# Start-up of the first block: which queue loads the activations and the rope table, an early ScalarE activation, and the order of VectorE's first rest and square steps

A Trainium2 kernel in raw Bass, reviewed for correctness before it was run.

## The reference

~~~python
import jax, jax.numpy as jnp
from jax import lax
import numpy as np
D_MODEL = 1024
BATCH = 1
SEQ = 512
DEPTH = 2
HEAD_DIM = 64
ROPE_THETA = 10000.0
EPS = 1e-6
NEG_INF = -1e30
Q_BLOCK = 128
MLA_HEADS = 8
MLA_Q_RANK = 256
MLA_KV_RANK = 128
MLA_NOPE_DIM = 64
MLA_ROPE_DIM = 32
MLA_V_DIM = 64
DIL_PATTERNS = ((128, 1), (512, 4), (2048, 16))
DIL_HEADS_PER_GROUP = 4
DIL_HEADS = DIL_HEADS_PER_GROUP * len(DIL_PATTERNS)
BAND_BLOCK = 128
NA_HEADS = 8
NA_KH = 8
NA_KW = 16
GRID_W = 64
N_BRANCH = 3
D_FF = -(-(8 * D_MODEL) // (3 * 256)) * 256
A_COLS = MLA_Q_RANK + MLA_KV_RANK + MLA_ROPE_DIM
B_COLS = 3 * DIL_HEADS * HEAD_DIM
C_COLS = 3 * NA_HEADS * HEAD_DIM
G_COLS = N_BRANCH * D_MODEL
IN_COLS = A_COLS + B_COLS + C_COLS + G_COLS
IN_SPLITS = (MLA_Q_RANK, MLA_Q_RANK + MLA_KV_RANK, A_COLS, A_COLS + B_COLS, A_COLS + B_COLS + C_COLS)
A_OUT = MLA_HEADS * MLA_V_DIM
B_OUT = DIL_HEADS_PER_GROUP * HEAD_DIM
C_OUT = NA_HEADS * HEAD_DIM
def rms_norm(x, g):
    xf = x.astype(jnp.float32)
    y = xf * lax.rsqrt(jnp.mean(xf * xf, axis=-1, keepdims=True) + EPS)
    return (y * g.astype(jnp.float32)).astype(x.dtype)
def rope_tables(seq_len, dim):
    pos = jnp.arange(seq_len, dtype=jnp.float32)
    inv = jnp.power(ROPE_THETA, -jnp.arange(0, dim, 2, dtype=jnp.float32) / dim)
    ang = pos[:, None] * inv[None, :]
    return jnp.cos(ang), jnp.sin(ang)
def apply_rope(x, cos, sin):
    xf = x.astype(jnp.float32)
    x1, x2 = jnp.split(xf, 2, axis=-1)
    return jnp.concatenate([x1 * cos - x2 * sin, x2 * cos + x1 * sin], axis=-1).astype(x.dtype)
def mla_mixer(c_q, c_kv, k_rope, g_q, g_kv, w_uq, w_ukv):
    B, S = c_q.shape[0], c_q.shape[1]
    q = (rms_norm(c_q, g_q) @ w_uq).reshape(B, S, MLA_HEADS, MLA_NOPE_DIM + MLA_ROPE_DIM)
    kv = (rms_norm(c_kv, g_kv) @ w_ukv).reshape(B, S, MLA_HEADS, MLA_NOPE_DIM + MLA_V_DIM)
    cos, sin = rope_tables(S, MLA_ROPE_DIM)
    q_nope = q[..., :MLA_NOPE_DIM]
    q_rope = apply_rope(q[..., MLA_NOPE_DIM:], cos[:, None], sin[:, None])
    k_nope, v = kv[..., :MLA_NOPE_DIM], kv[..., MLA_NOPE_DIM:]
    k_rope = apply_rope(k_rope, cos, sin)
    scale = (MLA_NOPE_DIM + MLA_ROPE_DIM) ** -0.5
    nb = S // Q_BLOCK
    def to_blocks(t):
        return t.reshape(B, nb, Q_BLOCK, *t.shape[2:]).swapaxes(0, 1)
    def attend(blk):
        qn, qr = blk
        s = (jnp.einsum('bqhd,bkhd->bhqk', qn, k_nope, preferred_element_type=jnp.float32)
             + jnp.einsum('bqhr,bkr->bhqk', qr, k_rope, preferred_element_type=jnp.float32)) * scale
        p = jax.nn.softmax(s, axis=-1).astype(v.dtype)
        return jnp.einsum('bhqk,bkhd->bqhd', p, v)
    o = lax.map(attend, (to_blocks(q_nope), to_blocks(q_rope)))
    return o.swapaxes(0, 1).reshape(B, S, A_OUT)
def banded_attention(q, k, v, radius):
    N, L, H, D = q.shape
    nb = -(-L // BAND_BLOCK)
    Lp = nb * BAND_BLOCK
    kw = BAND_BLOCK + 2 * radius
    qb = jnp.pad(q, ((0, 0), (0, Lp - L), (0, 0), (0, 0))).reshape(N, nb, BAND_BLOCK, H, D)
    pad_k = ((0, 0), (radius, Lp - L + radius), (0, 0), (0, 0))
    idx = jnp.arange(nb)[:, None] * BAND_BLOCK + jnp.arange(kw)[None, :]
    kb = jnp.pad(k, pad_k)[:, idx]
    vb = jnp.pad(v, pad_k)[:, idx]
    s = jnp.einsum('ncqhd,nckhd->nchqk', qb, kb, preferred_element_type=jnp.float32) * (D ** -0.5)
    qpos = jnp.arange(nb)[:, None] * BAND_BLOCK + jnp.arange(BAND_BLOCK)[None, :]
    kpos = (idx - radius)[:, None, :]
    mask = (jnp.abs(qpos[:, :, None] - kpos) <= radius) & (kpos >= 0) & (kpos < L)
    s = jnp.where(mask[None, :, None], s, NEG_INF)
    m = jnp.max(s, axis=-1, keepdims=True)
    e = jnp.exp(s - m)
    den = jnp.sum(e, axis=-1, keepdims=True)
    p = (e / den).astype(v.dtype)
    lse = (m + jnp.log(den))[..., 0]
    o = jnp.einsum('nchqk,nckhd->ncqhd', p, vb).reshape(N, Lp, H, D)[:, :L]
    lse = lse.transpose(0, 1, 3, 2).reshape(N, Lp, H)[:, :L]
    return o, lse
def dilated_mixer(q, k, v):
    B, S = q.shape[0], q.shape[1]
    H, D = DIL_HEADS_PER_GROUP, HEAD_DIM
    outs, lses = [], []
    for g, (window, dilation) in enumerate(DIL_PATTERNS):
        hs = slice(g * H, (g + 1) * H)
        L = S // dilation
        def split(t):
            return t[:, :, hs].reshape(B, L, dilation, H, D).swapaxes(1, 2).reshape(B * dilation, L, H, D)
        o, lse = banded_attention(split(q), split(k), split(v), window // (2 * dilation))
        outs.append(o.reshape(B, dilation, L, H, D).swapaxes(1, 2).reshape(B, S, H, D))
        lses.append(lse.reshape(B, dilation, L, H).swapaxes(1, 2).reshape(B, S, H))
    alpha = jax.nn.softmax(jnp.stack(lses), axis=0).astype(q.dtype)
    o = jnp.einsum('gbsh,gbshd->bshd', alpha, jnp.stack(outs))
    return o.reshape(B, S, B_OUT)
def neighbourhood_mixer(q, k, v, rpb):
    B, S, H, D = q.shape
    rows = S // GRID_W
    kh = min(NA_KH, rows)
    r = jnp.arange(rows)
    c = jnp.arange(GRID_W)
    rs = jnp.clip(r - kh // 2, 0, rows - kh)
    cs = jnp.clip(c - NA_KW // 2, 0, GRID_W - NA_KW)
    key_cols = cs[:, None] + jnp.arange(NA_KW)[None, :]
    dc = key_cols - c[:, None] + (NA_KW - 1)
    scale = D ** -0.5
    def attend_row(inp):
        q_row, r0, r_i = inp
        key_rows = r0 + jnp.arange(kh)
        idx = key_rows[None, :, None] * GRID_W + key_cols[:, None, :]
        kg = k[:, idx].reshape(B, GRID_W, kh * NA_KW, H, D)
        vg = v[:, idx].reshape(B, GRID_W, kh * NA_KW, H, D)
        dr = key_rows - r_i + (NA_KH - 1)
        bias = rpb[:, dr[None, :, None], dc[:, None, :]].reshape(H, GRID_W, kh * NA_KW)
        s = jnp.einsum('bchd,bcnhd->bhcn', q_row, kg, preferred_element_type=jnp.float32) * scale
        s = s + bias.astype(jnp.float32)[None]
        p = jax.nn.softmax(s, axis=-1).astype(v.dtype)
        return jnp.einsum('bhcn,bcnhd->bchd', p, vg)
    q_rows = q.reshape(B, rows, GRID_W, H, D).swapaxes(0, 1)
    o = lax.map(attend_row, (q_rows, rs, r))
    return o.swapaxes(0, 1).reshape(B, S, C_OUT)
def first_inputs(seed: int = 0) -> dict:
    key = jax.random.key(seed)
    ks = jax.random.split(key, 17)
    def normal(k, shape, fan_in):
        return jax.random.normal(k, shape, jnp.float32) * (fan_in ** -0.5)
    def gain(k, shape):
        return 1.0 + 0.01 * jax.random.normal(k, shape, jnp.float32)
    return {
        'x': jax.random.normal(ks[0], (BATCH, SEQ, D_MODEL), jnp.float32),
        'w_in': normal(ks[1], (DEPTH, D_MODEL, IN_COLS), D_MODEL),
        'g_mix': gain(ks[2], (DEPTH, D_MODEL)),
        'g_q': gain(ks[3], (DEPTH, MLA_Q_RANK)),
        'g_kv': gain(ks[4], (DEPTH, MLA_KV_RANK)),
        'w_uq': normal(ks[5], (DEPTH, MLA_Q_RANK, MLA_HEADS * (MLA_NOPE_DIM + MLA_ROPE_DIM)), MLA_Q_RANK),
        'w_ukv': normal(ks[6], (DEPTH, MLA_KV_RANK, MLA_HEADS * (MLA_NOPE_DIM + MLA_V_DIM)), MLA_KV_RANK),
        'rpb': 0.1 * jax.random.normal(ks[7], (DEPTH, NA_HEADS, 2 * NA_KH - 1, 2 * NA_KW - 1), jnp.float32),
        'w_pa': normal(ks[8], (DEPTH, A_OUT, D_MODEL), A_OUT),
        'w_pb': normal(ks[9], (DEPTH, B_OUT, D_MODEL), B_OUT),
        'w_pc': normal(ks[10], (DEPTH, C_OUT, D_MODEL), C_OUT),
        'w_o': normal(ks[11], (DEPTH, D_MODEL, D_MODEL), D_MODEL),
        'g_ffn': gain(ks[12], (DEPTH, D_MODEL)),
        'w1': normal(ks[13], (DEPTH, D_MODEL, D_FF), D_MODEL),
        'w3': normal(ks[14], (DEPTH, D_MODEL, D_FF), D_MODEL),
        'w2': normal(ks[15], (DEPTH, D_FF, D_MODEL), D_FF),
        'g_final': gain(ks[16], (D_MODEL,)),
    }
def first_block(x, w_in, g_mix, g_q, g_kv, w_uq, w_ukv, rpb, w_pa, w_pb, w_pc, w_o, g_ffn, w1, w3, w2, g_final):
    B, S = x.shape[0], x.shape[1]
    cos_b, sin_b = rope_tables(S, HEAD_DIM)
    for l in range(DEPTH):
        h = rms_norm(x, g_mix[l])
        proj = h @ w_in[l]
        c_q, c_kv, k_r, qkv_b, qkv_c, gate_logits = jnp.split(proj, IN_SPLITS, axis=-1)
        y_a = mla_mixer(c_q, c_kv, k_r, g_q[l], g_kv[l], w_uq[l], w_ukv[l])
        qkv_b = qkv_b.reshape(B, S, 3, DIL_HEADS, HEAD_DIM)
        q_b = apply_rope(qkv_b[:, :, 0], cos_b[:, None], sin_b[:, None])
        k_b = apply_rope(qkv_b[:, :, 1], cos_b[:, None], sin_b[:, None])
        y_b = dilated_mixer(q_b, k_b, qkv_b[:, :, 2])
        qkv_c = qkv_c.reshape(B, S, 3, NA_HEADS, HEAD_DIM)
        y_c = neighbourhood_mixer(qkv_c[:, :, 0], qkv_c[:, :, 1], qkv_c[:, :, 2], rpb[l])
        gates = jax.nn.sigmoid(gate_logits.astype(jnp.float32)).astype(x.dtype).reshape(B, S, N_BRANCH, D_MODEL)
        merged = (gates[:, :, 0] * (y_a @ w_pa[l])
                  + gates[:, :, 1] * (y_b @ w_pb[l])
                  + gates[:, :, 2] * (y_c @ w_pc[l]))
        x = x + merged @ w_o[l]
        h = rms_norm(x, g_ffn[l])
        x = x + (jax.nn.silu(h @ w1[l]) * (h @ w3[l])) @ w2[l]
    return rms_norm(x, g_final)
ATTN_W = D_MODEL // 2
N_Q_HEADS = ATTN_W // HEAD_DIM
N_KV_HEADS = N_Q_HEADS // 4
GQA_GROUP = N_Q_HEADS // N_KV_HEADS
KV_W = N_KV_HEADS * HEAD_DIM
CONV_W = D_MODEL // 4
CONV_HEADS = CONV_W // HEAD_DIM
CONV_K = 3
FFT_W = D_MODEL // 4
FFT_GROUP_DIM = 64
FFT_GROUPS = FFT_W // FFT_GROUP_DIM
MIX_W = ATTN_W + CONV_W + FFT_W
IN_SIZES = (ATTN_W, KV_W, KV_W, ATTN_W, CONV_W, CONV_W, CONV_W, CONV_W, FFT_W, FFT_W)
IN_W = sum(IN_SIZES)
ROPE_HALF = HEAD_DIM // 2
RMS_EPS = 1e-6
LN_EPS = 1e-5
DEEPNORM_ALPHA = (2 * DEPTH) ** 0.25
DEEPNORM_BETA = (8 * DEPTH) ** -0.25
ADA_SCALE = 0.1
def _layer_norm(x, eps):
    xf = x.astype(jnp.float32)
    mu = jnp.mean(xf, axis=-1, keepdims=True)
    xc = xf - mu
    var = jnp.mean(xc * xc, axis=-1, keepdims=True)
    return (xc * lax.rsqrt(var + eps)).astype(x.dtype)
def _rms_norm(x, gain):
    xf = x.astype(jnp.float32)
    y = xf * lax.rsqrt(jnp.mean(xf * xf, axis=-1, keepdims=True) + RMS_EPS)
    return (y * gain.astype(jnp.float32)).astype(x.dtype)
def _axial_angles(seq_len):
    rows = seq_len // GRID_W
    row_pos = jnp.repeat(jnp.arange(rows, dtype=jnp.float32), GRID_W)
    col_pos = jnp.tile(jnp.arange(GRID_W, dtype=jnp.float32), rows)
    inv_freq = 1.0 / (ROPE_THETA ** (jnp.arange(0, ROPE_HALF, 2, dtype=jnp.float32) / ROPE_HALF))
    return row_pos[:, None] * inv_freq, col_pos[:, None] * inv_freq
def _rope_half(x, ang):
    cos = jnp.cos(ang)[:, None, :].astype(x.dtype)
    sin = jnp.sin(ang)[:, None, :].astype(x.dtype)
    x1, x2 = jnp.split(x, 2, axis=-1)
    return jnp.concatenate([x1 * cos - x2 * sin, x2 * cos + x1 * sin], axis=-1)
def _axial_rope(x, row_ang, col_ang):
    xr, xc = jnp.split(x, 2, axis=-1)
    return jnp.concatenate([_rope_half(xr, row_ang), _rope_half(xc, col_ang)], axis=-1)
def _attention(q, k, v):
    b, s = q.shape[0], q.shape[1]
    nb = s // Q_BLOCK
    scale = HEAD_DIM ** -0.5
    qg = q.reshape(b, nb, Q_BLOCK, N_KV_HEADS, GQA_GROUP, HEAD_DIM).transpose(1, 0, 2, 3, 4, 5)
    def block(qb):
        scores = jnp.einsum('bqkgd,bskd->bkgqs', qb, k,
                            preferred_element_type=jnp.float32) * scale
        p = jax.nn.softmax(scores, axis=-1).astype(v.dtype)
        return jnp.einsum('bkgqs,bskd->bqkgd', p, v)
    o = lax.map(block, qg)
    return o.transpose(1, 0, 2, 3, 4, 5).reshape(b, s, ATTN_W)
def _short_conv(u, w):
    s = u.shape[1]
    pad = CONV_K // 2
    up = jnp.pad(u, ((0, 0), (pad, pad), (0, 0)))
    return sum(up[:, j:j + s, :] * w[j] for j in range(CONV_K))
def _fourier(u, f_mix):
    b, s = u.shape[0], u.shape[1]
    ug = u.reshape(b, s, FFT_GROUPS, FFT_GROUP_DIM).astype(jnp.float32)
    f = jnp.fft.fft2(ug, axes=(1, 3), norm='ortho').real.astype(u.dtype)
    f = jnp.einsum('bsgc,gcd->bsgd', f, f_mix)
    return f.reshape(b, s, FFT_W)
def _split_indices():
    return np.cumsum(np.array(IN_SIZES))[:-1].tolist()
def second_inputs(seed: int = 0) -> dict:
    key = jax.random.key(seed)
    ks = jax.random.split(key, 12)
    f32 = jnp.float32
    x = jax.random.normal(ks[0], (BATCH, SEQ, D_MODEL), f32)
    c = jax.random.normal(ks[1], (BATCH, D_MODEL), f32)
    w_ada = jax.random.normal(ks[2], (DEPTH, D_MODEL, 3 * D_MODEL), f32) * (D_MODEL ** -0.5) * ADA_SCALE
    b_ada = jax.random.normal(ks[3], (DEPTH, 3 * D_MODEL), f32) * 0.01
    w_in = jax.random.normal(ks[4], (DEPTH, D_MODEL, IN_W), f32) * (D_MODEL ** -0.5)
    q_gain = 1.0 + 0.05 * jax.random.normal(ks[5], (DEPTH, HEAD_DIM), f32)
    k_gain = 1.0 + 0.05 * jax.random.normal(ks[6], (DEPTH, HEAD_DIM), f32)
    conv_w = jax.random.normal(ks[7], (DEPTH, CONV_K, CONV_W), f32) * (CONV_K ** -0.5)
    f_mix = jax.random.normal(ks[8], (DEPTH, FFT_GROUPS, FFT_GROUP_DIM, FFT_GROUP_DIM), f32) * (FFT_GROUP_DIM ** -0.5)
    w_out = jax.random.normal(ks[9], (DEPTH, MIX_W, D_MODEL), f32) * (MIX_W ** -0.5) * DEEPNORM_BETA
    ln_g = 1.0 + 0.05 * jax.random.normal(ks[10], (DEPTH, D_MODEL), f32)
    ln_b = 0.01 * jax.random.normal(ks[11], (DEPTH, D_MODEL), f32)
    return {"x": x, "c": c, "w_ada": w_ada, "b_ada": b_ada, "w_in": w_in,
            "q_gain": q_gain, "k_gain": k_gain, "conv_w": conv_w, "f_mix": f_mix,
            "w_out": w_out, "ln_g": ln_g, "ln_b": ln_b}
def second_block(x, c, w_ada, b_ada, w_in, q_gain, k_gain, conv_w, f_mix, w_out, ln_g, ln_b):
    b, s, _ = x.shape
    row_ang, col_ang = _axial_angles(s)
    split_idx = _split_indices()
    for l in range(DEPTH):
        mod = c @ w_ada[l] + b_ada[l]
        shift, scale, gate = jnp.split(mod, 3, axis=-1)
        h = _layer_norm(x, LN_EPS) * (1.0 + scale[:, None, :]) + shift[:, None, :]
        proj = h @ w_in[l]
        q, k, v, g_a, cu, cb, cc, g_c, fu, g_f = jnp.split(proj, split_idx, axis=-1)
        q = _axial_rope(_rms_norm(q.reshape(b, s, N_Q_HEADS, HEAD_DIM), q_gain[l]), row_ang, col_ang)
        k = _axial_rope(_rms_norm(k.reshape(b, s, N_KV_HEADS, HEAD_DIM), k_gain[l]), row_ang, col_ang)
        v = v.reshape(b, s, N_KV_HEADS, HEAD_DIM)
        y_attn = _attention(q, k, v) * jax.nn.silu(g_a)
        y_conv = cb * _short_conv(cc * cu, conv_w[l]) * jax.nn.silu(g_c)
        y_four = _fourier(fu, f_mix[l]) * jax.nn.silu(g_f)
        y = jnp.concatenate([y_attn, y_conv, y_four], axis=-1) @ w_out[l]
        x = _layer_norm(DEEPNORM_ALPHA * x + (1.0 + gate[:, None, :]) * y, LN_EPS) * ln_g[l] + ln_b[l]
    return x
def setup_inputs(seed=0):
    out = dict(first_inputs(seed))
    for name, value in second_inputs(seed + 1).items():
        if name != "x":
            out[name + "_2"] = value
    return out
def reference(
    x, w_in, g_mix, g_q, g_kv, w_uq, w_ukv, rpb, w_pa, w_pb, w_pc, w_o, g_ffn, w1, w3, w2,
    g_final, c_2, w_ada_2, b_ada_2, w_in_2, q_gain_2, k_gain_2, conv_w_2, f_mix_2, w_out_2,
    ln_g_2, ln_b_2,
):
    x = first_block(
        x, w_in, g_mix, g_q, g_kv, w_uq, w_ukv, rpb, w_pa, w_pb, w_pc, w_o, g_ffn, w1, w3, w2,
        g_final,
    )
    return second_block(
        x, c_2, w_ada_2, b_ada_2, w_in_2, q_gain_2, k_gain_2, conv_w_2, f_mix_2, w_out_2,
        ln_g_2, ln_b_2,
    )
_drawn_inputs = setup_inputs
def setup_inputs(seed=0):
    import zlib
    import numpy as np
    out = dict(_drawn_inputs(seed))
    spreads = {}
    factors = {'g_mix': 8.0,
     'g_q': 8.0,
     'g_kv': 8.0,
     'rpb': 4.804,
     'g_ffn': 5.306,
     'g_final': 5.468,
     'b_ada_2': 8.0,
     'q_gain_2': 8.0,
     'k_gain_2': 8.0,
     'ln_b_2': 3.899}
    for name, (base, spread) in spreads.items():
        noise = np.random.default_rng([zlib.crc32(name.encode()), seed]).standard_normal(out[name].shape)
        drawn = base * np.exp(spread * noise) if base else spread * noise
        out[name] = __import__('jax').numpy.asarray(drawn.astype(out[name].dtype))
    for name, factor in factors.items():
        out[name] = (out[name] * factor).astype(out[name].dtype)
    return out
~~~

## The kernel before

This version passed the check below.

Parts that the change does not touch are left out, as marked.

~~~python
from contextlib import ExitStack, contextmanager
import numpy as np
import concourse.bass as bass
from concourse import mybir
F32 = mybir.dt.float32
F32R = mybir.dt.float32r
ALU = mybir.AluOpType
ACT = mybir.ActivationFunctionType
AX_X = mybir.AxisListType.X
P = 128
T = 512
D = 1024
DC = D // P
DEPTH = 2
NQB = T // P
HALF_T = T // 2 + 2
HD = 64
EPS = 1e-6
LN_EPS = 1e-5
NEG = -1e30
THETA = 10000.0
GRID = 64
ROWS = T // GRID
UNIT = DC * P
Q_RANK, KV_RANK, A_HEADS, NOPE, ROPE = 256, 128, 8, 64, 32
A_SCALE = (NOPE + ROPE) ** -0.5
HD_SCALE = HD ** -0.5
B_HEADS = 4
B_TILES = 3 * B_HEADS * HD // P
C_HEADS = 8
C_TILES = C_HEADS * HD // P
C_WIN = 256
C_START = [0, 64, 192, 256]
C_BIAS = [0, 1, 1, 2]
C_VSTART = [0, 64, 128, 192, 256, 320, 384]
RADIUS = 64
D_FF = 2816
FF_TILES = D_FF // P
FF_PARTS = [8, 8, 6]
A_COLS = Q_RANK + KV_RANK + ROPE
B_COL = A_COLS
C_COL = B_COL + 3 * 12 * HD
G_COL = C_COL + 3 * C_HEADS * HD
HALF = UNIT // 2
Y_A, Y_B, Y_C = (0, 14), (4, 18), (6, 10)
B_Q, B_K, B_KREST = 0, 12, (16, 10, 17, 11)
ALPHA = (2 * DEPTH) ** 0.25
IN2_UNITS = 22
ADA_UNITS = 24
# ... lines 50 to 73 left out
def build(nc, d):
    ctx = ExitStack()
    with ctx:
# ... lines 77 to 86 left out
        TILE = 4 * T
# ... lines 88 to 128 left out
        places = [y_at + i * TILE for i in range(16, 20)] + [hd + i * TILE for i in (18, 19, 8, 9, 10, 11, 12)]
        q_parts = [at(f"q_parts{i}", [P, T], o, F32R) for i, o in enumerate(places[0:8])]
        k_lead = [at(f"k_lead{i}", [P, T], o, F32R) for i, o in enumerate(places[8:10])]
        prob = own("prob", [P, 2, 768])
        pt = own("pt", [P, 2, 768])
# ... lines 134 to 138 left out
        tmp = [pt[:].rearrange("p a b -> p (a b)")[:, i * T:(i + 1) * T] for i in range(3)]
        rope = own("rope", [P, 2, T])
        tab_at = room(2 * TILE)
        tab_a = at("tab_a", [P, 2, T], tab_at)
# ... lines 143 to 149 left out
        ones, headsel = cst[:, 2 * P:2 * P + 1], cst[:, 2 * P + 2:2 * P + 4]
        v1_all = own("v1_all", [P, DEPTH + 1, N_V1])
        v1 = own("v1", [P, N_V1])
        gnext = own("gnext", [P, DC])
# ... lines 154 to 167 left out
        rden = own("rden", [P, 8])
        one = own("one", [P, 1])
        dummy = own("dummy", [P, 16])
        otok = own("otok", [P, T])
        ps = [ctx.enter_context(nc.psum_tensor(f"ps{b}", [P, T], F32)) for b in range(8)]
        def sem(name):
            return ctx.enter_context(nc.semaphore(name))
# ... lines 175 to 246 left out
        y2_done = sem("y2_done")
        in_x = [sem(f"in_x{i}") for i in range(DC // 2)]
        in_cst, in_tab, in_fmix = sem("in_cst"), sem("in_tab"), sem("in_fmix")
        rope_in, in_rope = sem("rope_in"), sem("in_rope")
        out_done = sem("out_done")
        dve_step = sem("dve_step")
        def b_order(ph, dst, src):
            return dst.rearrange("p f (i r) -> p f i r", r=4)[:, :, :, ph], src
# ... lines 255 to 258 left out
                    src.rearrange("p f (c r) -> p f c r", r=ROWS))
        K_PAIRS = A_HEADS // 2
        KV_STEPS = K_PAIRS + NQB
        UNITS_1 = (77, 76)
        X_COLS = 2 * NQB + len(C_VSTART)
        AT_PHASE, AT_COL, AT_C = NQB, 2 * NQB, 16
        sqa = [ada_acc[:, 0, 0:T], ada_acc[:, 0, T:2 * T], ada_acc[:, 1, 0:T]]
        N_CST, N_TAB = 2, 5
        block = ctx.enter_context(nc.Block())
        @block.sync
        def _(sp):
            split_n = [Count(), Count()]
            ud_n, ada_n = [Count(1), Count(1)], [Count(), Count()]
            ln_n, kv_n, rope_n = Count(), Count(), Count()
            def load(s, src, cols=UNIT, wait=True):
                if wait:
                    sp.wait_ge(split[s], split_n[s].next())
                to = raw[:, s, :]
                if cols < UNIT:
                    to = to.rearrange("p (h c) -> p h c", h=2)[:, :, 0:cols // 2]
                    src = src.rearrange("p (h c) -> p h c", h=2)
                sp.dma_start(to, src).then_inc(landed[s], 16)
            def load_ada(s, src):
                sp.wait_ge(ada_used[s], ada_n[s].next())
                sp.dma_start(raw[:, s, :], src).then_inc(landed[s], 16)
            for t, name in ((v1_all, "v1"), (cst, "cst")):
                sp.dma_start(t[:], d[name]).then_inc(in_cst, 16)
            for i, sm in enumerate(in_x):
                r = slice(2 * i, 2 * i + 2)
                sp.dma_start(x[:, r], d["xT"][:, r]).then_inc(sm, 16)
            sp.dma_start(rope[:], d["rope_b"]).then_inc(in_rope, 16)
            with repeat(sp, DEPTH, [(split_n[0], UNITS_1[0]), (split_n[1], UNITS_1[1]), (rope_n, 3),
                                    (kv_n, KV_STEPS), (ada_n[0], 12), (ada_n[1], 12)]) as lay:
                def abc(first, pairs):
                    with repeat(sp, pairs, [(split_n[0], 1), (split_n[1], 1)]) as j:
                        for s in range(2):
                            load(s, d["w_abc"][lay, 2 * j + (first + s)])
                abc(0, 11)
                for s in range(2):
                    load(s, d["w_a"][lay, s])
                sp.wait_ge(c_ready, rope_n.next(3))
                sp.dma_start(rope[:], d["rope_b"]).then_inc(in_rope, 16)
                for s in range(2):
                    load(s, d["w_ada"][lay, s])
                with repeat(sp, DC // 2 - 1, [(ada_n[0], 1), (ada_n[1], 1)]) as j:
                    for s in range(2):
                        load_ada(s, d["w_ada"][lay, 2 * j + (2 + s)])
                load_ada(0, d["w_a"][lay, 2])
                load(0, d["w_ada"][lay, DC])
                load_ada(1, d["w_ada"][lay, DC + 1])
                with repeat(sp, DC - 1, [(ada_n[0], 1), (ada_n[1], 1)]) as j:
                    for s in range(2):
                        load_ada(s, d["w_ada"][lay, 2 * j + (DC + 2 + s)])
                for s in range(2):
                    load_ada(s, d["w_abc"][lay, 22 + s])
                sp.wait_ge(kv_got, kv_n.next(KV_STEPS))
                sp.dma_start(bias_c[:], d["bias_c"][lay]).then_inc(bias_in, 16)
                abc(24, 5)
# ... lines 317 to 326 left out
                with repeat(sp, DC // 2, [(split_n[0], 1), (split_n[1], 1)]) as j:
                    for s in range(2):
                        load(s, d["w_o"][lay, 2 * j + s])
                for part, n in enumerate(FF_PARTS):
                    with repeat(sp, n, [(split_n[0], 1), (split_n[1], 1)]) as j:
                        for s in range(2):
                            load(s, d["w13"][lay, j + 8 * part, s])
                    with repeat(sp, DC // 2, [(split_n[0], 1), (split_n[1], 1)]) as j:
                        for s in range(2):
                            load(s, d["w2_%d" % part][lay, 2 * j + s], n * P)
            sp.wait_ge(in_rope, 16 * (DEPTH + 1))
            sp.dma_start(rope[:], d["rope_2"]).then_inc(rope_in, 16)
            sp.dma_start(chdft[:], d["chdft"]).then_inc(rope_in, 16)
            for s in range(2):
# ... lines 341 to 364 left out
        def _(pool):
# ... lines 366 to 368 left out
            def cut(s, cols=UNIT):
                pool.wait_ge(landed[s], land_n[s].next(16))
                n = done_n[s].next()
                for first, free, made in ((0, half_used[s], half_split[s]), (HALF, unit_done[s], split[s])):
                    r = slice(first, first + cols // 2)
                    pool.wait_ge(free, n)
                    pool.tensor_tensor(whi[:, s, r], raw[:, s, r], one[:, 0:1].to_broadcast([P, cols // 2]),
                                       ALU.mult).then_inc(hi_made, 1)
                    pool.wait_ge(hi_made, hi_n.next())
# ... lines 378 to 399 left out
            def pairs(n, cols=UNIT):
                with repeat(pool, n, [(land_n[0], 16), (land_n[1], 16), (done_n[0], 1), (done_n[1], 1), (hi_n, 4)]):
                    for s in range(2):
                        cut(s, cols)
            pool.wait_ge(dve_step, 1)
            with repeat(pool, DEPTH, [(land_n[0], (UNITS_1[0] + 12) * 16), (land_n[1], (UNITS_1[1] + 12) * 16),
                                      (done_n[0], UNITS_1[0]), (done_n[1], UNITS_1[1]),
# ... lines 407 to 424 left out
                pairs(DC // 2)
                for part, n in enumerate(FF_PARTS):
                    pairs(n)
                    pairs(DC // 2, n * P)
# ... lines 429 to 439 left out
        def _(pe):
# ... lines 441 to 447 left out
            qn_n, qs_n, chu_n, dft_n, fou_n, y2_n, ex_n = Count(), Count(), Count(), Count(), Count(), Count(), Count()
            def tiles(bank, s, n, moving, rest, m=P, half=None, each=None):
                out = ps[bank][0:m, :]
                per = n // 2 if half is None else n
                for c in range(n):
                    part, k = (c // per, c % per) if half is None else (half, c)
                    w = slice(part * HALF + k * m, part * HALF + (k + 1) * m)
                    if each:
                        pe.wait_ge(*each(c))
                    if k == 0:
                        pe.wait_ge((half_split, split)[part][s], split_n[s].now())
                    nc.tensor.matmul(out, whi[:, s, w], moving[:, c, :], start=(c == 0), stop=False)
                    nc.tensor.matmul(out, whi[:, s, w], rest[:, c, :], start=False, stop=False)
                    last = nc.tensor.matmul(out, wlo[:, s, w], moving[:, c, :], start=False, stop=(c == n - 1))
                    if half is None and c == per - 1:
                        last.then_inc(half_used[s], 1)
                return last
            def unit(s, n, moving, rest, m=P, each=None):
                pe.wait_ge(bank_free[s], free_n[s].next())
                split_n[s].next()
                tiles(s, s, n, moving, rest, m, each=each).then_inc(unit_done[s], 1)
            def pairs(times, n, moving, rest, each=None):
                if each:
                    unit(0, n, moving, rest, each=each)
                    unit(1, n, moving, rest)
                with repeat(pe, times - 1 if each else times,
                            [(split_n[0], 1), (split_n[1], 1), (free_n[0], 1), (free_n[1], 1)]):
                    for s in range(2):
                        unit(s, n, moving, rest)
            def chunk_by_chunk(sm, count, n):
                first = count.now() - n + 1
                return lambda c: (sm, first + c)
# ... lines 480 to 780 left out
            def layer_norm(parts):
                for i, (part, wait) in enumerate(parts):
                    pe.wait_ge(*wait)
                    sums = nc.tensor.matmul(ps[5][:], ones.to_broadcast([P, P]), part, start=(i == 0),
# ... lines 785 to 790 left out
            with repeat(pe, DEPTH, [(split_n[0], 15), (split_n[1], 15), (free_n[0], 15), (free_n[1], 15),
# ... lines 792 to 857 left out
                def g_scores(qb, hh, bank):
                    group, block_of_q = hh // 4, slice(qb * P, (qb + 1) * P)
                    q = q_parts[2 * (hh % 4) + group]
                    nc.tensor.matmul(ps[bank][:], q[:, block_of_q], k_lead[group][:], start=True, stop=False)
# ... lines 862 to 883 left out
        def _(act):
# ... lines 885 to 894 left out
            def root(cols, first=0):
                act.wait_ge(var_ready, var_n.next())
                nc.scalar.activation(std[:, first:first + cols], var[:, first:first + cols], ACT.Sqrt).then_inc(std_ready, 1)
            def gained(c, gain):
                nc.scalar.activation(h[:, c, :], x[:, c, :], ACT.Copy, scale=gain[:, c:c + 1]).then_inc(hhi_ready, 1)
                nc.scalar.activation(s32[:, c, :], x[:, c, :], ACT.Square).then_inc(sq_ready, 1)
            def next_input(gain):
                for c in range(DC):
                    act.wait_ge(bank_free[c % 2], free_n[c % 2].next())
                    gained(c, gain)
            def attention(n_heads, cols, src, move_pt, y_out, ring, gated=False, between=None):
                n = NQB * n_heads
# ... lines 907 to 909 left out
                    act.wait_ge(nm_ready, nm_n.next())
                    qb, hh = i // n_heads, i % n_heads
                    nc.scalar.activation(ring[i % len(ring)], src(i), ACT.Exp, bias=negmax[:, i % 4:i % 4 + 1],
                                         scale=1.0, accum_out=den[:, qb % 2, hh:hh + 1]).then_inc(p_ready, 1)
                for i in range(n + 3):
                    if i == 0:
                        for k in range(ahead):
                            expo(k)
                        if between:
                            between()
                    if i < n and move_pt:
                        act.wait_ge(t_done, t_n.next())
                        first = (6, 0)[i % 2] if chunks <= 4 else 6
                        if chunks > 4:
                            nc.scalar.activation(pt[:, i % 2, 4 * P:cols], ps[0][:, 0:cols - 4 * P], ACT.Copy)
                        nc.scalar.activation(pt[:, i % 2, 0:min(chunks, 4) * P], ps[first][:, 0:min(chunks, 4) * P],
                                             ACT.Copy).then_inc(pt_ready, 1)
                    if i + ahead < n:
                        expo(i + ahead)
                    if i >= 2 and (i - 2) % n_heads == 0 and i > 2:
                        qb = (i - 2) // n_heads - 1
                        dst, srcy = y_out(qb, 0)
                        if gated:
                            act.wait_ge(yg_ready, yg_n.next())
                        else:
                            act.wait_ge(yt_done, yt_n.next())
                        nc.scalar.activation(dst, srcy, ACT.Copy).then_inc(yhi_ready, 1)
            act.wait_ge(in_cst, 16 * N_CST)
            for c in range(DC):
                act.wait_ge(in_x[c // 2], 16)
                gained(c, v1_all[:, 0, :])
            for t, name in ((tab_a, "tab_a"), (mask_b, "mask_b"), (cvec, "cvec"),
                            (gfin, "gfin"), (v2_all, "v2")):
                act.dma_start(t[:], d[name]).then_inc(in_tab, 16)
            with repeat(act, DEPTH, [(ud_n[0], UNITS_1[0]), (ud_n[1], UNITS_1[1]), (free_n[0], 55), (free_n[1], 55), (var_n, 3),
                                     (sum_n, 2), (fin_n, 22), (proj_n, 8), (c_n, 3), (kv_n, KV_STEPS - 1), (nm_n, 80),
                                     (t_n, 80), (yt_n, 12), (gl_n, 3 * DC), (m_n, DC), (ff_n, FF_TILES)]):
                def rope_tiles(scale, times):
                    with repeat(act, times, [(ud_n[0], 1), (ud_n[1], 1), (fin_n, 2)]):
                        for s in range(2):
                            act.wait_ge(fin_done, fin_n.next())
                            act.wait_ge(unit_done[s], ud_n[s].next())
                            nc.scalar.activation(prob[:, s, 0:T], ps[s][:], ACT.Copy, scale=scale)
                            for half in range(4):
                                to, frm = 32 * half, 32 * (half ^ 1)
                                last = nc.scalar.activation(tmp[s][to:to + 32, :], ps[s][frm:frm + 32, :], ACT.Copy,
                                                            scale=scale)
                            last.then_inc(bank_free[s], 1)
                def v_tiles(times, order):
                    with repeat(act, times, [(ud_n[0], 1), (ud_n[1], 1), (fin_n, 2)]):
                        for s in range(2):
                            act.wait_ge(fin_done, fin_n.next())
                            dst, src = order(tmp[s], ps[s][:])
                            copy_out(s, dst, src)
                act.wait_ge(sum_ready, sum_n.next())
# ... lines 965 to 972 left out
                def lead(src, to, halves):
                    for hh in range(B_HEADS):
                        r = slice(HD * (hh % 2), HD * (hh % 2) + HD)
                        for other in range(halves):
                            half = (hh + other) % 2
# ... lines 978 to 984 left out
                for u in range(3):
                    act.wait_ge(unit_done[u % 2], ud_n[u % 2].next())
                    nc.scalar.activation(c3[:, u, :], ps[u % 2][:], ACT.Copy)
                    nc.scalar.activation(sqa[u], ps[u % 2][:], ACT.Square).then_inc(bank_free[u % 2], 1)
                ud_n[1].next()
                root(2 * NQB, AT_C)
                def y_block(at, n, order):
                    def out(qb, rest):
                        return order(qb, y[:, at[rest]:at[rest] + n, :],
                                     ps[(7, 1)[qb % 2]][:, 0:n * P].rearrange("p (f q) -> p f q", q=P))
                    return out
# ... lines 996 to 1048 left out
                root(NQB)
                for part, n in enumerate(FF_PARTS):
                    with repeat(act, n, [(ud_n[0], 1), (ud_n[1], 1), (free_n[0], 1), (free_n[1], 1), (ff_n, 1)]) as j:
                        ud_n[0].next()
# ... lines 1053 to 1065 left out
            def layer_norm(emit):
                for c in range(DC):
                    act.wait_ge(hn_ready, hn_n.next())
                    nc.scalar.activation(lnsq[:, c, :], s32[:, c, :], ACT.Square).then_inc(sq_ready, 1)
                root(NQB)
                for c in range(DC):
                    act.wait_ge(hn_ready, hn_n.next())
                    emit(c)
            with repeat(act, DEPTH, [(ud_n[0], 15), (ud_n[1], 15), (var_n, 3), (hn_n, 4 * DC),
# ... lines 1075 to 1082 left out
                with repeat(act, 2, [(ud_n[0], 1), (ud_n[1], 1)]) as j:
                    for s in range(2):
                        act.wait_ge(unit_done[s], ud_n[s].next())
                        nc.scalar.activation(qk2[:, bass.ds(2 * j + s, 1), :].rearrange("p a t -> p (a t)"), ps[s][:], ACT.Copy)
                        nc.scalar.activation(sqt[:, bass.ds(2 * j + s, 1), :].rearrange("p a t -> p (a t)"), ps[s][:],
                                             ACT.Square).then_inc(bank_free[s], 1)
                act.wait_ge(unit_done[0], ud_n[0].next())
                nc.scalar.activation(qk2[:, 4, :], ps[0][:], ACT.Copy)
                nc.scalar.activation(sqt[:, 4, :], ps[0][:], ACT.Square).then_inc(bank_free[0], 1)
                copy_out(1, prob[:, 0, 0:T], ps[1][:])
                root(40)
# ... lines 1094 to 1098 left out
                def lead(t):
                    act.wait_ge(fin_done, fin_n.next() + 2)
                    for g in range(2):
                        r = slice(HD * g, HD * g + HD)
                        if t < 4:
                            last = nc.scalar.activation(q_parts[2 * t + g][r, :], qk2[r, t, :], ACT.Copy)
# ... lines 1105 to 1118 left out
                def last_gate():
                    gate(7)
                    for i in range(8):
                        t, blk = i // 4, i % 4
                        act.wait_ge(ch_done, ch_n.next())
                        nc.scalar.activation(ac[:, blk, t].rearrange("p k c -> p (k c)"), ps[5 + 2 * (i % 2)][:, 0:2 * P],
                                             ACT.Copy).then_inc(ch_used, 1)
                def g_out(qb, rest):
                    return (y[:, 8 * rest:8 * rest + 4, qb * P:(qb + 1) * P],
                            ytmp[:].rearrange("p (f q) -> p f q", q=P))
                attention(8, T, lambda i: ps[2 + i % 3][:], False, g_out, ring_3, gated=True,
# ... lines 1130 to 1142 left out
        def _(dve):
# ... lines 1144 to 1150 left out
            sig_n, mhi_n, mg_n, pr_n, ir_n, si_n = Count(), Count(), Count(), Count(3), Count(), Count()
            qb_n, odd_n, mix_n, y2hi_n, qhi_n, bl_n = Count(), Count(), Count(), Count(), Count(), Count()
            def step(instruction):
                instruction.then_inc(dve_step, 1)
                dve.wait_ge(dve_step, st_n.next())
            def roots(cols, first=0, signal=True):
                r = slice(first, first + cols)
                dve.wait_ge(std_ready, std_n.next())
                step(nc.vector.reciprocal(rs[:, r], std[:, r]))
                step(nc.vector.tensor_tensor(nt[:, r], rs[:, r], rs[:, r], ALU.mult))
                step(nc.vector.scalar_tensor_tensor(out=nt[:, r], in0=nt[:, r], scalar=-0.5,
                                                    in1=var[:, r], op0=ALU.mult, op1=ALU.mult))
                last = nc.vector.scalar_tensor_tensor(out=rs[:, r], in0=nt[:, r], scalar=1.5, in1=rs[:, r],
                                                      op0=ALU.add, op1=ALU.mult)
                last.then_inc(rs_ready, 1) if signal else step(last)
            def variance(bank, cols, first, width, eps):
                return nc.vector.tensor_scalar(var[:, first:first + cols], ps[bank][:, 0:cols], 1.0 / width, eps,
                                               ALU.mult, ALU.add)
            def x_norm(cols):
                dve.wait_ge(nsum_done, nsum_n.next())
                variance(6, cols, 0, D, EPS).then_inc(var_ready, 1)
                roots(cols)
            def token_scale(bank):
                dve.wait_ge(rsb_done, rsb_n.next())
                nc.vector.tensor_copy(rsb[:], ps[bank][:]).then_inc(rsb_ready, 1)
                dve.wait_ge(rsb_ready, rb_n.next())
                nc.vector.memset(dummy[:, 13:14], 0.0)
            def rest_and_square(c, gain):
                dve.wait_ge(hhi_ready, hhi_n.next())
                nc.vector.scalar_tensor_tensor(out=h[:, DC + c, :], in0=x[:, c, :], scalar=gain[:, c:c + 1],
                                               in1=h[:, c, :].bitcast(F32), op0=ALU.mult, op1=ALU.subtract).then_inc(h_ready, 1)
                dve.wait_ge(sq_ready, sq_n.next())
                if c > 0:
                    added = nc.vector.tensor_tensor(s32[:, 0, :], s32[:, 0, :], s32[:, c, :], ALU.add)
                    added.then_inc(sum_ready, 1) if c == DC - 1 else step(added)
            def add_x(first, m):
                chunk = x[:, bass.ds(m, 1), :].rearrange("p a t -> p (a t)")
                dve.wait_ge(unit_done[first], ud_n[first].next())
                nc.vector.tensor_tensor(chunk, ps[first][:], chunk, ALU.add).then_inc(bank_free[first], 1)
                free_n[first].next()
            def attention(n_heads, cols, maximum, move_pt, y_out, ring, gated=False, between=None):
                n = NQB * n_heads
                ob = (7, 1)
                def smax(i):
                    dve.wait_ge(s_done, s_n.next())
                    src = maximum(i // n_heads, i % n_heads, i)
                    nc.vector.tensor_reduce(negmax[:, i % 4:i % 4 + 1], src, AX_X, ALU.max,
                                            negate=True).then_inc(nm_ready, 1)
                for i in range(n + 4):
                    if i == 0:
                        for k in range(len(ring)):
                            smax(k)
                        if between:
                            between()
                    if i < n and move_pt:
                        dve.wait_ge(t_done, t_n.next())
                        nc.vector.tensor_copy(pt[:, i % 2, 0:cols], ps[(6, 0)[i % 2]][:, 0:cols]).then_inc(pt_ready, 1)
                    if i + len(ring) < n:
                        smax(i + len(ring))
                    if i > 0 and i % n_heads == 0 and i <= n:
                        qb = i // n_heads - 1
                        dve.wait_ge(o_done, o_n.next())
                        step(nc.vector.reciprocal(rden[:, 0:n_heads], den[:, qb % 2, 0:n_heads]))
                        nc.vector.tensor_tensor(
                            otok[:, 0:n_heads * HD].rearrange("p (h e) -> p h e", e=HD),
                            ps[ob[qb % 2]][:, 0:n_heads * HD].rearrange("p (h e) -> p h e", e=HD),
                            rden[:, 0:n_heads].unsqueeze(2).to_broadcast([P, n_heads, HD]),
                            ALU.mult).then_inc(on_ready, 1)
                    if gated and i > 2 and (i - 2) % n_heads == 0:
                        qb = (i - 2) // n_heads - 1
                        dve.wait_ge(yt_done, yt_n.next())
                        nc.vector.tensor_tensor(ytmp[:].rearrange("p (f q) -> p f q", q=P),
                                                ps[ob[qb % 2]][:].rearrange("p (f q) -> p f q", q=P),
                                                sg[:, 0:4, qb * P:(qb + 1) * P], ALU.mult).then_inc(yg_ready, 1)
                    if i > 3 and (i - 3) % n_heads == 0:
                        qb = (i - 3) // n_heads - 1
                        dve.wait_ge(yhi_ready, yhi_n.next())
                        hi_, src = y_out(qb, 0)
                        lo_, _ = y_out(qb, 1)
                        nc.vector.tensor_tensor(lo_, src, hi_.bitcast(F32), ALU.subtract).then_inc(y_ready, 1)
            nc.vector.memset(one[:], 1.0).then_inc(dve_step, 1)
            for i, (sm, v) in enumerate([(split[0], 1), (split[1], 1), (unit_done[0], 1), (unit_done[1], 1),
                                         (half_split[0], 1), (half_split[1], 1), (half_used[0], 1), (half_used[1], 1),
                                         (bank_free[0], 1), (bank_free[1], 1), (fin_done, 2), (gl_ready, 3),
                                         (pr_used, 3)]):
                nc.vector.memset(dummy[:, i:i + 1], 0.0).then_inc(sm, v)
            dve.wait_ge(in_cst, 16 * N_CST)
            for c in range(DC):
                dve.wait_ge(in_x[c // 2], 16)
                rest_and_square(c, v1_all[:, 0, :])
            with repeat(dve, DEPTH, [(st_n, STEPS_1), (ud_n[0], UNITS_1[0]), (ud_n[1], UNITS_1[1]), (free_n[0], 55), (free_n[1], 55),
                                     (nsum_n, 3), (std_n, 3), (rsb_n, 4), (hhi_n, 2 * DC), (post_n, 10), (rb_n, 3), (ir_n, 16),
                                     (proj_n, 8), (ch_n, 3), (bl_n, 2), (s_n, 80), (t_n, 80), (o_n, 12), (yhi_n, 12), (bias_n, 16),
                                     (adone_n, 1), (sq_n, 2 * DC), (sig_n, 3 * DC), (pr_n, 3 * DC), (si_n, FF_TILES), (mhi_n, DC + FF_TILES), (mg_n, DC + FF_TILES)]) as lay:
                step(nc.vector.tensor_copy(v1[:], v1_all[:, bass.ds(lay, 1), :].rearrange("p a v -> p (a v)")))
                step(nc.vector.tensor_copy(gnext[:], v1_all[:, bass.ds(lay + 1, 1), 0:DC].rearrange("p a v -> p (a v)")))
                x_norm(X_COLS)
                token_scale(7)
                dve.wait_ge(in_rope, ir_n.next(16))
                for i in range(2):
                    step(nc.vector.tensor_tensor(rope[:, i, :], rope[:, i, :], rsb[:], ALU.mult))
                nc.vector.memset(dummy[:, 13:14], 0.0)
                def b_rope(dst, first, times):
                    with repeat(dve, times, [(free_n[0], 1), (free_n[1], 1), (st_n, 2)]) as j:
                        for s in range(2):
                            dve.wait_ge(bank_free[s], free_n[s].next())
                            t = prob[:, s, 0:T]
                            nc.vector.tensor_tensor(tmp[s], tmp[s], rope[:, 1, :], ALU.mult)
                            step(nc.vector.tensor_tensor(t, t, rope[:, 0, :], ALU.mult))
                            to = dst[:, bass.ds(2 * j + (first + s), 1), :].rearrange("p a (f i) -> p (a i) f", f=4)
                            nc.vector.tensor_tensor(to, t.rearrange("p (i f) -> p i f", f=4),
                                                    tmp[s].rearrange("p (i f) -> p i f", f=4),
                                                    ALU.add).then_inc(fin_done, 1)
                def b_rest(src, lead, to):
                    dve.wait_ge(blead_ready, bl_n.next())
                    for hh in range(B_HEADS):
                        r = slice(HD * (hh % 2), HD * (hh % 2) + HD)
                        place, half = to(hh)
                        last = nc.vector.tensor_tensor(y[HD * half:HD * half + HD, place, :], src[r, hh // 2, :],
# ... lines 1270 to 1303 left out
                dve.wait_ge(rsb_done, rsb_n.next())
                for i, (g, bank) in enumerate(((16, 6), (17, 6), (18, 7))):
                    nc.vector.scalar_tensor_tensor(out=c3[:, i, :], in0=c3[:, i, :], scalar=v1[:, g:g + 1],
                                                   in1=ps[bank][:], op0=ALU.mult, op1=ALU.mult).then_inc(c_ready, 1)
# ... lines 1308 to 1327 left out
                def y_block(at, n, order):
                    def out(qb, rest):
                        return order(qb, y[:, at[rest]:at[rest] + n, :],
                                     ps[(7, 1)[qb % 2]][:, 0:n * P].rearrange("p (f q) -> p f q", q=P))
                    return out
# ... lines 1333 to 1336 left out
                nc.vector.tensor_copy(ka_[64:96, :, :], krt[64:96, :].unsqueeze(1).to_broadcast([32, A_HEADS, T]))
                for four, banks in enumerate(((0, 2), (5, 6))):
                    dve.wait_ge(proj_done, proj_n.now() + 4 * four + 2)
                    straight, turned = ps[banks[0]], tmp[four]
                    nc.vector.tensor_tensor(turned, ps[banks[1]][:], tab_a[:, 1, :], ALU.mult)
                    step(nc.vector.tensor_tensor(straight[:], straight[:], tab_a[:, 0, :], ALU.mult))
                    for e in range(4):
                        r = slice(32 * e, 32 * e + 32)
                        last = nc.vector.tensor_tensor(qa_[64:96, 4 * four + e, :], straight[r, :], turned[r, :], ALU.add)
                    last.then_inc(turns_read, 1)
# ... lines 1347 to 1367 left out
                def c_keys(first, units):
                    for t in range(2):
                        dve.wait_ge(unit_done[t], ud_n[t].next(units))
                        for half in range(2):
                            r = slice(HD * half, HD * half + HD)
                            to, frm = by_column(kc_[r, 2 * (first + t) + half, :], ps[t][r, :])
                            _, by = by_column(kc_[r, 2 * (first + t) + half, :], rsb[r, :])
# ... lines 1375 to 1387 left out
                with repeat(dve, DC // 2, [(ud_n[0], 5), (ud_n[1], 5), (sig_n, 6), (pr_n, 6), (mhi_n, 2), (st_n, 2)]) as j:
                    for e in range(2):
# ... lines 1390 to 1406 left out
                        nc.vector.tensor_tensor(mg[:, bass.ds(2 * j + (DC + e), 1), :].rearrange("p a t -> p (a t)"), t1,
                                                mg[:, bass.ds(2 * j + e, 1), :].rearrange("p a t -> p (a t)").bitcast(F32),
                                                ALU.subtract).then_inc(mg_ready, 1)
                def residual_and_input(gain):
                    for m in range(DC):
                        add_x(m % 2, m)
# ... lines 1413 to 1450 left out
            def sum_up(src, ready, count):
# ... lines 1452 to 1456 left out
                nc.vector.tensor_tensor(acc, acc, src[:, DC - 1, :], ALU.add).then_inc(sum_ready, 1)
            def layer_norm(gain, shift=None):
                dve.wait_ge(rsb_done, rsb_n.next())
                for c in range(DC):
# ... lines 1461 to 1476 left out
            with repeat(dve, DEPTH, [(st_n, STEPS_2), (ud_n[0], 15), (ud_n[1], 15), (nsum_n, 3), (std_n, 3), (rsb_n, 4),
# ... lines 1478 to 1540 left out
                for t in range(2):
                    put_y(t, conv_out[t])
                    free_n[t].next(15)
                def g_out(qb, rest):
                    return (y[:, 8 * rest:8 * rest + 4, qb * P:(qb + 1) * P],
                            ytmp[:].rearrange("p (f q) -> p f q", q=P))
# ... lines 1547 to 1572 left out
def tables():
# ... lines 1574 to 1580 left out
    rope_b = np.stack([np.tile(np.concatenate([c, c]), (2, 1)), np.tile(np.concatenate([-s, s]), (2, 1))], 1)
    c, s = angles(ROPE)
    cc, ss = np.concatenate([c, c]), np.concatenate([-s, s])
    tab_a = np.stack([np.tile(cc, (4, 1)), np.tile(ss, (4, 1))], 1)
# ... lines 1585 to 1587 left out
    for p in (np.repeat(np.arange(ROWS), GRID), np.tile(np.arange(GRID), ROWS)):
        a = (p.astype(f)[:, None] * inv).astype(f)
        parts.append((np.cos(a).T.astype(f), np.sin(a).T.astype(f)))
    rope_2 = np.stack([np.tile(np.concatenate([c for c, _ in parts for _ in range(2)]), (2, 1)),
                       np.tile(np.concatenate([q for _, s in parts for q in (-s, s)]), (2, 1))], 1)
# ... lines 1593 to 1622 left out
def kernel(**inputs):
# ... lines 1624 to 1666 left out
    two = [np.tile(a[k], (1, 2)).T[:, :, None] for k in ("q_gain_2", "k_gain_2")]
    arrays = dict(
# ... lines 1669 to 1678 left out
        v1=np.concatenate([np.concatenate([column(a[k]) for k in ("g_mix", "g_ffn", "g_q", "g_kv")], -1),
                           np.tile(column(a["g_final"])[:, None], (1, 1, 3))[:, :, 0:N_V1]], 1),
# ... lines 1681 to 1686 left out
    dram = {k: nc.dram_tensor(k, v.shape, mybir.dt.from_np(v.dtype), kind="ExternalInput").ap() for k, v in arrays.items()}
    dram["out"] = nc.dram_tensor("out", (P, DC, T), F32, kind="ExternalOutput").ap()
# ... lines 1689 to 1692 left out
~~~

## The change

The change shortens the time before the first matmuls. The four loads of `x` and the first load of `rope` move from the SP queue to the ACT queue, so SP goes from `v1` and `cst` straight to the weight units. ScalarE runs one small `Square` on `one` while the loads are in flight, so that the activation table is already loaded when `x` arrives. VectorE splits `rest_and_square` and runs the sum of squares four chunks behind the rests, so that `h_ready` reaches PE earlier.

~~~diff
--- before.py
+++ after.py
@@ -282,12 +282,8 @@
                 sp.wait_ge(ada_used[s], ada_n[s].next())
                 sp.dma_start(raw[:, s, :], src).then_inc(landed[s], 16)
             for t, name in ((v1_all, "v1"), (cst, "cst")):
                 sp.dma_start(t[:], d[name]).then_inc(in_cst, 16)
-            for i, sm in enumerate(in_x):
-                r = slice(2 * i, 2 * i + 2)
-                sp.dma_start(x[:, r], d["xT"][:, r]).then_inc(sm, 16)
-            sp.dma_start(rope[:], d["rope_b"]).then_inc(in_rope, 16)
             with repeat(sp, DEPTH, [(split_n[0], UNITS_1[0]), (split_n[1], UNITS_1[1]), (rope_n, 3),
                                     (kv_n, KV_STEPS), (ada_n[0], 12), (ada_n[1], 12)]) as lay:
                 def abc(first, pairs):
                     with repeat(sp, pairs, [(split_n[0], 1), (split_n[1], 1)]) as j:
@@ -933,8 +929,14 @@
                             act.wait_ge(yg_ready, yg_n.next())
                         else:
                             act.wait_ge(yt_done, yt_n.next())
                         nc.scalar.activation(dst, srcy, ACT.Copy).then_inc(yhi_ready, 1)
+            for i, sm in enumerate(in_x):
+                r = slice(2 * i, 2 * i + 2)
+                act.dma_start(x[:, r], d["xT"][:, r]).then_inc(sm, 16)
+            act.dma_start(rope[:], d["rope_b"]).then_inc(in_rope, 16)
+            act.wait_ge(dve_step, 1)
+            nc.scalar.activation(dummy[:, 14:15], one[:, 0:1], ACT.Square)
             act.wait_ge(in_cst, 16 * N_CST)
             for c in range(DC):
                 act.wait_ge(in_x[c // 2], 16)
                 gained(c, v1_all[:, 0, :])
@@ -1174,16 +1176,20 @@
                 dve.wait_ge(rsb_done, rsb_n.next())
                 nc.vector.tensor_copy(rsb[:], ps[bank][:]).then_inc(rsb_ready, 1)
                 dve.wait_ge(rsb_ready, rb_n.next())
                 nc.vector.memset(dummy[:, 13:14], 0.0)
-            def rest_and_square(c, gain):
+            def rest(c, gain):
                 dve.wait_ge(hhi_ready, hhi_n.next())
                 nc.vector.scalar_tensor_tensor(out=h[:, DC + c, :], in0=x[:, c, :], scalar=gain[:, c:c + 1],
                                                in1=h[:, c, :].bitcast(F32), op0=ALU.mult, op1=ALU.subtract).then_inc(h_ready, 1)
+            def square(c):
                 dve.wait_ge(sq_ready, sq_n.next())
                 if c > 0:
                     added = nc.vector.tensor_tensor(s32[:, 0, :], s32[:, 0, :], s32[:, c, :], ALU.add)
                     added.then_inc(sum_ready, 1) if c == DC - 1 else step(added)
+            def rest_and_square(c, gain):
+                rest(c, gain)
+                square(c)
             def add_x(first, m):
                 chunk = x[:, bass.ds(m, 1), :].rearrange("p a t -> p (a t)")
                 dve.wait_ge(unit_done[first], ud_n[first].next())
                 nc.vector.tensor_tensor(chunk, ps[first][:], chunk, ALU.add).then_inc(bank_free[first], 1)
@@ -1236,9 +1242,13 @@
                 nc.vector.memset(dummy[:, i:i + 1], 0.0).then_inc(sm, v)
             dve.wait_ge(in_cst, 16 * N_CST)
             for c in range(DC):
                 dve.wait_ge(in_x[c // 2], 16)
-                rest_and_square(c, v1_all[:, 0, :])
+                rest(c, v1_all[:, 0, :])
+                if c > 3:
+                    square(c - 4)
+            for c in range(4, DC):
+                square(c)
             with repeat(dve, DEPTH, [(st_n, STEPS_1), (ud_n[0], UNITS_1[0]), (ud_n[1], UNITS_1[1]), (free_n[0], 55), (free_n[1], 55),
                                      (nsum_n, 3), (std_n, 3), (rsb_n, 4), (hhi_n, 2 * DC), (post_n, 10), (rb_n, 3), (ir_n, 16),
                                      (proj_n, 8), (ch_n, 3), (bl_n, 2), (s_n, 80), (t_n, 80), (o_n, 12), (yhi_n, 12), (bias_n, 16),
                                      (adone_n, 1), (sq_n, 2 * DC), (sig_n, 3 * DC), (pr_n, 3 * DC), (si_n, FF_TILES), (mhi_n, DC + FF_TILES), (mg_n, DC + FF_TILES)]) as lay:
~~~

## The check

The check is the build for the chip, then a run in the instruction-level simulator with its race detector on. The run must end, and the outputs must be finite and agree with the reference within bounds. The ways it can end:

A. it passes
B. a data race: two accesses to the same memory (SBUF, PSUM or DRAM) that nothing orders, a PSUM bank conflict among them
C. a semaphore race: a wait that different increments can meet, or an increment or clear that is not ordered with a wait and can change what the wait sees
D. deadlock or hang: instructions wait on each other for ever, whether the build finds the cycle, the simulator stops, or the run times out
E. NaN or inf turns up in an output or on the way
F. wrong values: finite, but they differ from the reference by more than the check allows
G. a read of memory that was never written or still holds another tile's data, or an access out of bounds
H. the build refuses the kernel: no space, an operand or instruction that the hardware rules do not allow, or a check of the builder such as low-precision accumulation
I. the chip stops the program with an error

## The review, before the run

**`rope` and `in_rope`.** This is the riskiest move, because one semaphore and one buffer now have writers on two DMA queues. ACT issues the first load. SP issues the reload in each layer and then `rope_2`.
- In trip 0 VectorE waits for 16 on `in_rope` through `ir_n.next(16)`, scales `rope` in place and uses it in `b_rope`. Later it increments `c_ready` three times.
- SP reloads only after `sp.wait_ge(c_ready, rope_n.next(3))`. The ACT load, its increment and every read of it therefore precede SP's write, through VectorE.
- The wait for 16 cannot be met by SP's increment, since that DMA starts after `c_ready` reaches 3. Trip 1 waits for 32 and has the same shape.
- The total is still 16 × 3 = 48, which matches `sp.wait_ge(in_rope, 16 * (DEPTH + 1))`.

**`x` and `in_x`.** Each of the four semaphores still gets one DMA of 16. ACT and VectorE both wait for 16 before they read chunks 2i and 2i+1. The visible later writes of `x`, in `add_x`, come after VectorE's own waits on `in_x`. No visible reader relied on SP's program order.

**The early activation.** `act.wait_ge(dve_step, 1)` is met by `nc.vector.memset(one[:], 1.0).then_inc(dve_step, 1)`, the first VectorE instruction shown, with no wait shown before it. Pool already waits the same way. The next increment of `dve_step` is the `step` in `square(1)`. That needs `sq_ready` at 2, which ACT produces only after this wait, so one increment alone can satisfy it. `one` is written before it is read.

**`dummy`.** The start-up list has 13 entries, columns 0 to 12, and the visible spacer uses column 13. Column 14 lies inside `[P, 16]` and overlaps none of them. A VectorE use of column 14 in an omitted line of the layer loop would follow VectorE's waits on `hhi_ready`, which ACT raises after this activation. An early use in Pool's omitted lines is the one collision that cannot be excluded by reading.

**Activation function.** `Square` without an explicit bias is already used in `gained`, so no new kind of operand appears. The ScalarE page of the Trainium skill says the compiler places the table load before each activation that needs one, so starting with `Square` is sound.

**VectorE order.** The sequence is rest 0..3, then rest 4, square 0, up to rest 7, square 3, then squares 4..7.
- `hhi_n` and `sq_n` each advance eight times, in chunk order, as before.
- `h_ready` receives eight increments in chunk order, so PE's `chunk_by_chunk` waits keep their meaning.
- `square(0)` only waits. Squares 1 to 6 make six `step` calls as before, so `st_n` enters the layer loop unchanged.
- `square(7)` raises `sum_ready` once.
- Each addition into `s32[:, 0, :]` follows the `step` of the one before. The interposed rests touch `x` and `h`, not `s32`.

**Deadlock.** ACT's `gained` loop waits only on `in_cst` and `in_x`, never on VectorE's squares, so a lag of four cannot close a cycle. The start-up memsets of VectorE come before its first wait shown. SP's first `load` waits on `split[s]`, which those memsets raise.

**Numerics, space and rules.** The summation order over chunks is unchanged, and no buffer is added. Transfer shapes are the same, and ACT already issues DMAs for `tab_a` and others. The inputs of the split VectorE instructions are unchanged.

**Names.** `rest`, `square` and the loop variables become locals of their engine functions. Visible uses of `rest` on VectorE are parameters of nested functions. A rebinding in an omitted line would break a later `rest_and_square` call while the kernel is being built.

The place of least trust is the shared `in_rope`, closed above by `c_ready`. After it come column 14 of `dummy` and the new names against the omitted lines.

Chances: A 0.92, B 0.025, C 0.015, D 0.01, E 0.003, F 0.007, G 0.005, H 0.013, I 0.002.

Forecast: A.

## The result

The version passed the check. It also gave the right result on a Trainium2 chip.

## An earlier try

An earlier version of this change failed with a data race:

~~~text
RaceCondition: Single-core race (core 0)
READ(one_125) without proper synchronization with prior op WRITE(one_125) which is DVE instruction #1, but this READ is only synchronized with DVE instructions through #0.
Prior Instruction I-8699 : DVE Memset out=[dt.float32@one_125_set:[[1, 128], [1, 1]]] mode=Const constant=1065353216  update:S[dve_step]++1
Current Instruction I-7117 : ACT Activation out=[dt.float32@dummy_126_set+14:[[16, 128], [1, 1]]] in=[dt.float32@one_125_set:[[1, 128], [1, 1]], 0, 1, 0] func=ActivationFunctionType.Square 
~~~

From that version to this one:

~~~diff
--- before.py
+++ after.py
@@ -928,18 +928,19 @@
                         if gated:
                             act.wait_ge(yg_ready, yg_n.next())
                         else:
                             act.wait_ge(yt_done, yt_n.next())
                         nc.scalar.activation(dst, srcy, ACT.Copy).then_inc(yhi_ready, 1)
             for i, sm in enumerate(in_x):
                 r = slice(2 * i, 2 * i + 2)
                 act.dma_start(x[:, r], d["xT"][:, r]).then_inc(sm, 16)
             act.dma_start(rope[:], d["rope_b"]).then_inc(in_rope, 16)
+            act.wait_ge(dve_step, 1)
             nc.scalar.activation(dummy[:, 14:15], one[:, 0:1], ACT.Square)
             act.wait_ge(in_cst, 16 * N_CST)
             for c in range(DC):
                 act.wait_ge(in_x[c // 2], 16)
                 gained(c, v1_all[:, 0, :])
             for t, name in ((tab_a, "tab_a"), (mask_b, "mask_b"), (cvec, "cvec"),
                             (gfin, "gfin"), (v2_all, "v2")):
                 act.dma_start(t[:], d[name]).then_inc(in_tab, 16)
             with repeat(act, DEPTH, [(ud_n[0], UNITS_1[0]), (ud_n[1], UNITS_1[1]), (free_n[0], 55), (free_n[1], 55), (var_n, 3),
~~~

## Which parts matter

Each of these was run through the same check:

- the change without its part at lines 286 to 289 (from `for i, sm in enumerate(in_x):`) of the kernel before: failed with a data race ("RaceCondition: Single-core race (core 0) / WRITE(x_49) without proper synchronization with prior op WRITE(x_49) that updates in_x0 to 16, but this WRITE only waited on in_x0 >= 0. Both are SDMA packets (numbered per (queue, engine) ring, over the whole run, in the order their producers registered them): prior is packets on HWDGE queue of Activation (qActDynamicHW) engines 0,1,2,3,4,5,6,7,8,9,10,11,12,13,14,15 (#0 on engine 0); current is packets on HWDGE queue of SP (qSPDynamicHW) engines 0,1,2,3,4,5,6,7,8,9,10,11,12,13,14,15 (#2 on engine 0): different ")
- the change without its part at lines 937 to 937 (from `act.wait_ge(in_cst, 16 * N_CST)`) of the kernel before: deadlocked ("DeadlockException: Deadlock detected! / simulate(): machine quiescent with 18 timeline(s) still parked — deadlock: /   core 0 I-11263: parked on SemWait { wait: SyncWait { sync_type: semaphore, id: 105, ant_name: Some("split0"), wait_mode: sem_ge_reg, wait_value: None, wait_reg: Some("SP_tmp_147") }, receive_overhead_ns: 0 }")

## Why

**The read of `one`.** This is the place that the evidence pins down best. The early activation `nc.scalar.activation(dummy[:, 14:15], one[:, 0:1], ACT.Square)` reads a tile that VectorE writes with `nc.vector.memset(one[:], 1.0).then_inc(dve_step, 1)`. The two engines share no program order, so only `act.wait_ge(dve_step, 1)` orders them.

The earlier try differs from this version by exactly that line. It failed with "READ(one_125) without proper synchronization with prior op WRITE(one_125)".

The value 1 is enough. The next increment of `dve_step` that can be seen comes from the `step` in `square(1)`. That step needs `sq_ready` to stand at 2, and ScalarE raises `sq_ready` in `gained`, after this wait. So the memset alone can satisfy the wait.

**One loader for `x`.** The four loads now stand only on ACT's queue. The run that kept the old part on SP had both queues write `x`, and it failed: "WRITE(x_49) without proper synchronization with prior op WRITE(x_49)". The prior write came from the Activation queue, the current one from SP, and the current one had "only waited on in_x0 >= 0". The removal on SP is therefore part of the correctness of the move.

**Some loader for `x`.** The run without ACT's new part deadlocked. In ACT's code, `act.wait_ge(in_x[c // 2], 16)` stands in the start-up loop before the layer loop. VectorE has its own `dve.wait_ge(in_x[c // 2], 16)` at the matching place.

With the loads gone from both queues, no instruction shown holds the increment those waits need. VectorE then never makes the first rests, PE lacks the input for its units, and weight slots are no longer freed. SP parked on `split0` is a late link of that chain. The message does not say which of SP's loads it is.

**`rope` and `in_rope`.** ACT's load brings `in_rope` to 16, and SP's reloads bring it to 32 and 48. VectorE waits through `ir_n.next(16)`, which gives 16 and then 32. SP's reload follows `sp.wait_ge(c_ready, rope_n.next(3))`, and `c_ready` is raised on VectorE after its wait on `in_rope`. The load on ACT's queue is thus complete before SP writes the same tile. The final wait for `16 * (DEPTH + 1)`, which is 48, still counts right.

Had ACT's load lacked its increment, VectorE's wait for 16 would stand before its increments of `c_ready`. SP's wait on `c_ready` stands before the reload that could raise `in_rope`, so by these waits alone the two would wait on each other. This slip was not run.

**The lag of four.** The order is rests 0 to 3, then rest c with square c − 4 for c from 4 to 7, then squares 4 to 7. Eight rests and eight squares keep `hhi_n` and `sq_n` at eight each. Squares 1 to 6 still make six `step` calls, and `square(7)` raises `sum_ready` once. Additions into `s32[:, 0, :]` stay in chunk order, so the rounding does not change. Dropping the tail `for c in range(4, DC):` would leave `sum_ready` unraised at start-up. Neither that slip nor the old order with the rest of the change was run.

**What stays open.** No run isolates the `rope` move or column 14 of `dummy`. The full version's pass covers both, along with the lines left out. Nothing shown measures whether the start-up became shorter.

## On a chip

This version also gave the right result on a Trainium2 chip, so correctness is not left to the simulator alone. That run does not show that a missing wait would have shown up there, since an unordered read can happen to come late enough, and no line shown reads the result in column 14 of `dummy`; the version without `act.wait_ge(dve_step, 1)` has no chip result shown. The time gained by the early activation and by the queue change is also not shown.

## The review in hindsight

The forecast was right. The deciding step for the early activation was: "`act.wait_ge(dve_step, 1)` is met by `nc.vector.memset(one[:], 1.0).then_inc(dve_step, 1)`". The review then checked that no later increment of `dve_step` could arrive first. The earlier try confirms that this wait carries the order, since without it the race detector reported exactly that read and that memset.

For `x`, the review counted one DMA of 16 per semaphore. The two runs with a part left out show two ways in which that count can go wrong, with two loaders or with none.

The review put `in_rope` first and named it the place of least trust, while the earlier try failed at `one`, which the review listed third. That try lacked the wait that the reviewed version has, so its failure does not speak against the ranking. The argument for `in_rope` stands in the code; no run tests it alone. The review also did not say what would happen if only one half of the queue move were made, although that pairing is what both left-out runs turn on.

## What to carry to other kernels

When a small warm-up instruction is added on one engine, look up who writes its input, however constant that input seems, and require a wait or a barrier that cannot be passed before that write is complete. When a load moves from one DMA queue to another, check that exactly one copy of that load remains: here two copies that nothing ordered raced on the destination, and with none the run deadlocked. The DMA page of the Trainium skill states that sharing an engine or a queue does not order two DMAs and that the completion semaphore does, so when two queues load the same bytes of a tile, there must be a chain of waits or explicit drains from the first load's completion, through every read of what it brought, to the second load's issue.
